# A change to a kernel

A Trainium2 kernel in Tile. Each change is traced through the code before it is run; then its result is given, and at the end why.

## The inputs

From the reference program:

~~~python
D_MODEL = 1024
BATCH = 1
SEQ = 256
DEPTH = 2
RET_HEADS = 4
RET_QK_DIM = D_MODEL // RET_HEADS
RET_V_DIM = 2 * RET_QK_DIM
RET_QK_TOTAL = RET_HEADS * RET_QK_DIM
RET_V_TOTAL = RET_HEADS * RET_V_DIM
RET_IN_COLS = 2 * RET_QK_TOTAL + 2 * RET_V_TOTAL
RET_CHUNK = 128
ROPE_BASE = 10000.0
CONV_WIDTH = 3
D_FF = 7 * D_MODEL // 2
N_EXPERTS = 8
TOP_K = 2
NORM_EPS = 1e-6
kernel_name = "hybrid_retention_shortconv_moe"
_drawn_inputs = setup_inputs
def setup_inputs(seed: int = 0) -> dict:
    key = jax.random.key(seed)
    ks = jax.random.split(key, 24)
    def w(k, shape, fan_in):
        return jax.random.normal(k, shape, jnp.float32) * (fan_in ** -0.5)
    def gain(k):
        return 1.0 + 0.02 * jax.random.normal(k, (D_MODEL,), jnp.float32)
    return {
        "x": jax.random.normal(ks[0], (BATCH, SEQ, D_MODEL), jnp.float32),
        "norm_mix0": gain(ks[1]),
        "ret_w_in": w(ks[2], (D_MODEL, RET_IN_COLS), D_MODEL),
        "ret_w_out": w(ks[3], (RET_V_TOTAL, D_MODEL), RET_V_TOTAL),
        "norm_ffn0": gain(ks[4]),
        "ffn_w_gate": w(ks[5], (D_MODEL, D_FF), D_MODEL),
        "ffn_w_up": w(ks[6], (D_MODEL, D_FF), D_MODEL),
        "ffn_w_down": w(ks[7], (D_FF, D_MODEL), D_FF),
        "norm_mix1": gain(ks[8]),
        "conv_w_in": w(ks[9], (D_MODEL, 3 * D_MODEL), D_MODEL),
        "conv_w": w(ks[10], (CONV_WIDTH, D_MODEL), CONV_WIDTH),
        "conv_w_out": w(ks[11], (D_MODEL, D_MODEL), D_MODEL),
        "norm_ffn1": gain(ks[12]),
        "moe_router": w(ks[13], (D_MODEL, N_EXPERTS), D_MODEL),
        "moe_w_gate": w(ks[14], (N_EXPERTS, D_MODEL, D_FF), D_MODEL),
        "moe_w_up": w(ks[15], (N_EXPERTS, D_MODEL, D_FF), D_MODEL),
        "moe_w_down": w(ks[16], (N_EXPERTS, D_FF, D_MODEL), D_FF),
        "norm_final": gain(ks[17]),
    }
def setup_inputs(seed=0):
    import zlib
    import numpy as np
    out = dict(_drawn_inputs(seed))
    spreads = {}
    factors = {}
    for name, (base, spread) in spreads.items():
        noise = np.random.default_rng([zlib.crc32(name.encode()), seed]).standard_normal(out[name].shape)
        drawn = base * np.exp(spread * noise) if base else spread * noise
        out[name] = __import__('jax').numpy.asarray(drawn.astype(out[name].dtype))
    for name, factor in factors.items():
        out[name] = (out[name] * factor).astype(out[name].dtype)
    return out
~~~

## The kernel

This version passes the check below. Parts that the changes do not touch are left out, as marked.

~~~python
from contextlib import ExitStack
import numpy as np
import concourse.bass as bass
import concourse.tile as tile
from concourse import mybir
F32 = mybir.dt.float32
F32R = mybir.dt.float32r
I32 = mybir.dt.int32
BF16 = mybir.dt.bfloat16
AF = mybir.ActivationFunctionType
OP = mybir.AluOpType
AX = mybir.AxisListType
P = 128
S = 256
D = 1024
NE = 8
NU = 14
EPS = 1e-6
N_DENSE = 90
N_MOE = 3 * NU * NE
NPC = N_DENSE + N_MOE
# ... lines 22 to 32 stand in the diff
    order = list(range(N_DENSE))
    for s in range(NU * NE):
        order += [N_DENSE + 3 * s, N_DENSE + 3 * s + 1]
        if s:
            order.append(N_DENSE + 3 * (s - 1) + 2)
    order.append(N_DENSE + 3 * (NU * NE - 1) + 2)
    return order
class Trunk:
    def __init__(self, ctx, tc, w, x, gT, gfin, convw, router, cst, eoh, out):
        self.ctx, self.tc, self.nc = ctx, tc, tc.nc
        self.w, self.x, self.convw, self.gfin = w, x, convw, gfin
        self.router, self.cst, self.eoh, self.out, self.gT_dram = router, cst, eoh, out, gT
        self.order = consumption_order()
        pool = lambda name, bufs, **k: ctx.enter_context(tc.tile_pool(name=name, bufs=bufs, **k))
        self.rawp = pool("raw", R_BUFS)
        self.hp = pool("wh", H_BUFS)
        self.lp = pool("wl", L_BUFS)
        self.com = pool("common", 1)
        self.sm = pool("small", 4)
        self.accp = pool("acc", 4, space=bass.MemoryType.PSUM)
# ... lines 53 to 69 stand in the diff
        elif j == NPC - 1:
            cuts = LAST_CUTS
        for f in cuts:
# ... lines 73 to 102 stand in the diff
    def split(self, h, l, src, scale=None):
        nc = self.nc
        if scale is None:
            nc.scalar.activation(h, src, AF.Copy)
            nc.vector.tensor_tensor(l, src, h.bitcast(F32), op=OP.subtract)
        else:
            nc.scalar.activation(h, src, AF.Copy, scale=scale)
            nc.vector.scalar_tensor_tensor(l, src, scale, h.bitcast(F32), op0=OP.mult, op1=OP.subtract)
    def splits(self, parts):
        nc = self.nc
        for h, l, src, scale in parts:
            nc.scalar.activation(h, src, AF.Copy, scale=scale)
        for h, l, src, scale in parts:
            nc.vector.scalar_tensor_tensor(l, src, scale, h.bitcast(F32), op0=OP.mult, op1=OP.subtract)
    def setup(self):
# ... lines 118 to 120 left out
        self.gT = self.com.tile([P, 4, 8], F32, name="gT")
        self.mhalf = self.com.tile([P, 1], F32, name="mhalf")
        nc.vector.memset(self.mhalf, -0.5)
        self.junk = self.com.tile([P, 512], BF16, name="junk")
        self.zero = self.com.tile([P, 512], BF16, name="zero")
# ... lines 126 to 139 stand in the diff
            self.nc.tensor.matmul(p, self.zero[:, 0:P], self.zero, start=True, stop=True)
    def late_setup(self):
        nc = self.nc
# ... lines 143 to 146 left out
    def new_xT(self):
        return [self.com.tile([P, 8, 256], F32R, name="xT", bufs=3) for _ in range(2)]
    def powr(self, out, src):
        self.nc.gpsimd.tensor_tensor(out, src, self.mhalf, op=OP.pow)
    def stats(self, tb):
        nc = self.nc
        ss = self.sm.tile([P, 4], F32, name="ss")
        for hf in range(2):
            nc.scalar.activation(self.junk, self.h[:, tb, hf * 512:(hf + 1) * 512], AF.Square,
                                 accum_out=ss[:, hf:hf + 1])
        return self.rstd(ss)
    def rstd(self, ss):
        nc = self.nc
        nc.vector.tensor_tensor(ss[:, 2:3], ss[:, 0:1], ss[:, 1:2], op=OP.add)
        nc.vector.tensor_scalar(ss[:, 2:3], ss[:, 2:3], 1.0 / D, EPS, op0=OP.mult, op1=OP.add)
        r = self.sm.tile([P, 1], F32, name="rs")
        self.powr(r, ss[:, 2:3])
        return r
    def to_T(self, n, xT, gi):
        nc = self.nc
        tb, q = divmod(n, 2)
        p = self.ps().rearrange("p (k t) -> p k t", k=4)
        for k in range(4):
# ... lines 170 to 196 stand in the diff
            for k in range(2):
                kb = 2 * half + k
                self.mm(o[tb], x(0, kb, tb), WH[:, k], kb == 0, False)
                self.mm(o[tb], x(1, kb, tb), WH[:, k], False, False)
# ... lines 201 to 233 stand in the diff
        for p, r in zip(o, rs):
            sg = pool.tile([P, 256], F32, name="sg", bufs=len(o))
            nc.scalar.activation(sg, p[:, 0:256], AF.Silu, scale=r)
# ... lines 237 to 240 left out
    def hid_T(self, pool, hs):
        nc = self.nc
        ntb = len(hs)
        p = self.ps()[:, 0:ntb * 256].rearrange("p (k t) -> p k t", k=2)
        for tb in range(ntb):
            for k in range(2):
                nc.tensor.transpose(p[:, k, tb * P:(tb + 1) * P], hs[tb][:, k * P:(k + 1) * P], self.ident)
        hH = pool.tile([P, 2, ntb * P], F32R, name="hH", bufs=ntb)
        hL = pool.tile([P, 2, ntb * P], F32R, name="hL", bufs=ntb)
        self.split(hH, hL, p)
        return lambda a, k, tb: (hH, hL)[a][:, k, tb * P:(tb + 1) * P]
    def retention(self, base, rp, after):
# ... lines 253 to 260 stand in the diff
        rs, rsq = [], []
        def rotary(o, name):
            a = rp.tile([P, 2, 256], F32, name="tmp", bufs=2)
            b = rp.tile([P, 2, 256], F32, name="tmp", bufs=2)
# ... lines 265 to 270 left out
        def transpose_o(og):
            oT = self.com.tile([P, 2, 4, 256], F32R, name="xT", bufs=3)
            for tb in range(2):
                p = self.ps().rearrange("p (k t) -> p k t", k=4)
                for k in range(4):
                    nc.tensor.transpose(p[:, k], og[tb][:, k * P:(k + 1) * P], self.ident)
                f = (slice(None), slice(None), slice(tb * P, (tb + 1) * P))
                self.split(oT[:, 0][f], oT[:, 1][f], p)
            return [lambda a, k, tb, q=q: oT[:, a, 2 * q + k, tb * P:(tb + 1) * P] for q in range(2)]
        x = lambda a, kb, tb: xT[a][:, kb, tb * P:(tb + 1) * P]
# ... lines 281 to 295 stand in the diff
                    nc.vector.tensor_tensor(r2, r, r, op=OP.mult)
                    nc.vector.tensor_scalar(r2, r2, 1.0 / 512, None, op0=OP.mult)
                    rsq.append(r2)
                self.late_setup()
            else:
                vp = self.gate_up(at, x, 2)
# ... lines 302 to 312 left out
            if hd:
                oT = transpose_o(prev)
            sH = rp.tile([P, 384], F32R, name="sH")
            sL = rp.tile([P, 384], F32R, name="sL")
            def scores():
                sp = self.ps()
                for d in range(2):
# ... lines 320 to 326 stand in the diff
                self.split(sH, sL, sm)
            gps = self.gate_up(at, x, 2, scores)
            at += 2
            sgs = []
            for tb in range(2):
                sg = rp.tile([P, 512], F32, name="tmp", bufs=2)
# ... lines 333 to 335 left out
            for tb in range(2):
# ... lines 337 to 343 left out
                ss = self.sm.tile([P, 4], F32, name="ss")
                nc.scalar.activation(self.junk, o, AF.Square, accum_out=ss[:, 0:1])
                nc.vector.tensor_scalar(ss[:, 1:2], ss[:, 0:1], rsq[tb], EPS, op0=OP.mult, op1=OP.add)
                self.powr(ss[:, 2:3], ss[:, 1:2])
                nc.vector.tensor_tensor(ss[:, 3:4], ss[:, 2:3], rs[tb], op=OP.mult)
                og = rp.tile([P, 512], F32, name="og", bufs=2)
# ... lines 350 to 359 stand in the diff
        x = lambda a, kb, tb: xT[a][:, kb, tb * P:(tb + 1) * P]
        accs = self.banks()
        at = base
        hs = rs = None
        for u in range(NU):
            box = {}
            def mid():
                if hs is not None:
# ... lines 368 to 416 stand in the diff
                nc.vector.tensor_scalar(ys[:, j], u[:, j, 0:256], wc[:, cb, 0:1], None, op0=OP.mult)
                for i in (1, 2):
                    nc.vector.scalar_tensor_tensor(ys[:, j], u[:, j, i:i + 256], wc[:, cb, i:i + 1], ys[:, j],
                                                   op0=OP.mult, op1=OP.add)
# ... lines 421 to 436 stand in the diff
            self.tT = self.com.tile([P, 8, 256], F32, name="xT", bufs=3)
        tb, q = divmod(n, 2)
        p = self.ps().rearrange("p (k t) -> p k t", k=4)
# ... lines 440 to 450 stand in the diff
        nc, tc = self.nc, self.tc
        cm, gR, tT = self.cm, self.gR, self.tT
# ... lines 453 to 469 stand in the diff
            c2 = mp.tile([P, 8, 8], F32, name="c2")
            rank = mp.tile([P, 8], F32, name="rank")
            nc.vector.tensor_tensor(c1, lo, le, op=OP.is_gt)
            nc.vector.tensor_tensor(c2, lo, le, op=OP.is_equal)
            nc.vector.tensor_tensor(c2, c2, tri, op=OP.mult)
# ... lines 475 to 515 stand in the diff
        def gates2():
            nc.vector.tensor_tensor(ex, ex, sel, op=OP.mult)
            nc.vector.tensor_reduce(mx, ex, axis=AX.X, op=OP.add)
# ... lines 519 to 526 left out
        def overflow2():
            p = self.ps()
            self.mm(p[:, 0:1], ones, fr, True, True)
# ... lines 530 to 548 stand in the diff
            for i in range(2):
                for tb in range(2):
                    self.mm(p[:, i:i + 1], t[:, tb, i], rs[tb], tb == 0, tb == 1)
            RS[pr] = mp.tile([P, 2], F32, name="rslot", bufs=2)
            return lambda: nc.vector.tensor_copy(RS[pr], p[:, 0:2])
        def slots(pr):
            t = PS[pr].bitcast(F32)
            p = self.ps()
# ... lines 557 to 563 stand in the diff
                for tb in range(2):
                    self.mm(pg[:, i:i + 1], t[:, tb, i], gts[:, tb, e:e + 1], tb == 0, tb == 1)
            GS[pr] = mp.tile([P, 2], F32, name="gs", bufs=2)
            def ev():
                nc.scalar.activation(PT[pr].rearrange("p e b t -> p (e b t)"), p, AF.Copy)
                nc.vector.tensor_copy(GS[pr], pg[:, 0:2])
# ... lines 570 to 592 stand in the diff
            e, u = divmod(s, NU)
            pr = e // 2
            todo = []
# ... lines 596 to 603 left out
            if e and u in (1, 3):
                todo.append(lambda: scale_y(e - 1, u // 2, accs[e - 1]))
            elif e and u in (2, 4):
# ... lines 607 to 616 stand in the diff
                    todo.append(gather(pr + 1, u - 6))
            return todo
        at = base
        hs = None
        for s in range(NU * NE):
            e, u = divmod(s, NU)
            box = {}
            def mid():
                if hs is not None:
                    box["T"] = self.hid_T(mp, hs)
                box["todo"] = extras(s)
            X = XP[e]
            if s == FALLBACK_AT:
                self.fallback(mp, pos, gts, rs, tH, tL, iota)
            o = self.gate_up(at, lambda a, kb, tb: X[:, kb, a], 1, mid)
            at += 2
# ... lines 633 to 667 stand in the diff
            accs[e] = [self.bank(), self.bank()]
        self.rows(at, T, [accs[e]], ((0, 0), (0, 1)), u == 0, u == NU - 1)
    def fallback(self, mp, pos, gts, rs, tH, tL, iota):
# ... lines 671 to 673 left out
        with tc.If(n > 0), tc.For_i(0, NE, 1) as e:
# ... lines 675 to 678 left out
            for i, src in enumerate((pos, gts)):
                m = mp.tile([P, 2, 8], F32, name="colm")
                nc.vector.tensor_tensor(m, src, oh, op=OP.mult)
                nc.vector.tensor_reduce(col[:, i], m, axis=AX.X, op=OP.add)
            nc.vector.tensor_scalar(col[:, 0], col[:, 0], -128.0, None, op0=OP.add)
# ... lines 684 to 690 stand in the diff
                for i, src in enumerate((tH, tL)):
                    for tb in range(2):
# ... lines 693 to 699 stand in the diff
            nc.vector.tensor_copy(oneT.rearrange("p a t -> p (a t)"), p[:, 0:256])
            pg = self.ps()
            for tb in range(2):
# ... lines 703 to 708 left out
            wt = self.com.tile([P, 2048], F32, name="xT", bufs=3)
            def piece(k):
                nc.sync.dma_start(wt, wm[bass.ds(e, 1), k].rearrange("a p c -> p (a c)"))
                return wt
            for u in range(NU):
                o = self.ps()
                for q in range(2):
# ... lines 716 to 724 stand in the diff
                    nc.tensor.transpose(p[:, k * P:(k + 1) * P], h[:, k * P:(k + 1) * P], self.ident)
                nc.vector.tensor_copy(hT, p[:, 0:256].rearrange("p (a t) -> p a t", a=2))
                t = piece(3 * u + 2).rearrange("p (k c) -> p k c", k=2)
                for k in range(2):
                    for hf in range(2):
                        self.mm(acc[hf], hT[:, k], t[:, k, hf * 512:(hf + 1) * 512],
# ... lines 731 to 737 stand in the diff
                    self.mm(p, oneT[:, tb], ys, True, True)
                    nc.vector.tensor_tensor(self.h[:, tb, f], self.h[:, tb, f], p, op=OP.add)
    def run(self):
        tc = self.tc
        self.setup()
# ... lines 743 to 757 stand in the diff
def body(ctx, tc, *args):
    t = Trunk(ctx, tc, *args)
    ctx.enter_context(tc.manual_schedule())
    t.run()
def constants():
# ... lines 763 to 771 left out
    for hd in range(4):
        lgam = np.log(1.0 - 2.0 ** (-5.0 - hd))
        at = C_MASK + hd * 384
        for jb, cols, o in ((0, i, 0), (1, i[:, P:], 256)):
# ... lines 776 to 785 left out
def pack(ret_w_in, ret_w_out, ffn_w_gate, ffn_w_up, ffn_w_down, conv_w_in, conv_w_out,
         moe_w_gate, moe_w_up, moe_w_down):
    w = np.empty((NPC, P, 2048), np.float32)
    n = [0]
# ... lines 790 to 801 stand in the diff
            for q in range(2):
                r = (hd - 1) * 512 + q * 256
                put(ret_w_out[r:r + 256], 2)
    def gate_up(g, u, k):
        for q in range(2):
            t = w[n[0]].reshape(P, 4, 2, 256)
            for i, m in enumerate((g, u)):
                t[:, :, i] = m[q * 512:(q + 1) * 512, k * 256:(k + 1) * 256].reshape(4, P, 256).transpose(1, 0, 2)
            n[0] += 1
    for u in range(NU + 1):
        if u < NU:
            gate_up(ffn_w_gate, ffn_w_up, u)
        if u:
# ... lines 815 to 821 stand in the diff
    for e in range(NE):
        for u in range(NU):
# ... lines 824 to 849 left out
~~~

## The check

Each version is built for the chip and then run in the instruction-level simulator with its race detector on. The run must end, and the outputs must be finite and agree with the reference within bounds. A version can fail by a data race, a semaphore race, a deadlock, NaN or inf, wrong values, a read of memory that it has not written, or a refusal by the build. The simulator fills memory that was never written with NaN and refuses most reads of bytes that still belong to an earlier tile. Tile gives a tile its slot at its first write; tiles of one tag take their slots in the order in which the code first writes them, while other ready work may be reordered; a deadlock over slots is found when the kernel is built.

## Change 1, to the kernel above

~~~diff
--- before.py
+++ after.py
@@ -22,11 +22,14 @@
 C_ID, C_COS, C_SIN, C_MASK = 0, 128, 384, 640
 C_IOTA, C_LT, C_ONES, C_TRI, C_E = 2176, 2304, 2432, 2560, 2624
 C_ALL = 2640
-R_BUFS = 13
+R_BUFS = 14
 H_BUFS = 4
 L_BUFS = 4
 LA = 2
-WARM = 3
+WARM = 6
+WARM0 = 8
+WARM2 = 3
+FILL = 0
 LAST_CUTS = [slice(c, c + 512) for c in (0, 1024, 512, 1536)]
 FALLBACK_AT = 7 * 14 + 6
 def consumption_order():
@@ -53,17 +56,19 @@
         self.psp = pool("ps", 4, space=bass.MemoryType.PSUM)
         self.raw, self.W = {}, {}
         self.n_dma = self.n_split = 0
+        self.la, self.limit = LA, 2 * NPC - 1
     def ps(self):
         return self.psp.tile([P, 512], F32, name="ps")
     def bank(self):
         return self.accp.tile([P, 512], F32, name="acc")
     def banks(self):
         return [[self.bank(), self.bank()] for _ in range(2)]
-    def dma_next(self):
+    def dma_next(self, t=None):
         j = self.n_dma
         if j >= NPC:
             return
-        t = self.rawp.tile([P, 2048], F32, name="raw")
+        if t is None:
+            t = self.rawp.tile([P, 2048], F32, name="raw")
         cuts = [slice(0, 2048)]
         if j < 2:
             cuts = [slice(0, 1024), slice(1024, 2048)]
@@ -73,30 +78,41 @@
             self.nc.sync.dma_start(t[:, f], self.w[self.order[j]][:, f])
         self.raw[j] = t
         self.n_dma += 1
-    def split_next(self):
+    def split_next(self, later=None):
         n = self.n_split
         j, half = divmod(n, 2)
-        new = lambda: (self.hp.tile([P, 1024], F32R, name="wh"), self.lp.tile([P, 1024], F32R, name="wl"))
+        self.W[n] = h, l = self.hp.tile([P, 1024], F32R, name="wh"), self.lp.tile([P, 1024], F32R, name="wl")
+        self.n_split += 1
         if j == NPC - 1:
-            self.W[n], self.W[n + 1] = new(), new()
-            cuts = LAST_CUTS
-            self.n_split += 2
+            for i in range(2):
+                self.split_h(n, i)
+            return
+        r = self.raw[j][:, half * 1024:(half + 1) * 1024]
+        self.nc.scalar.activation(h, r, AF.Copy)
+        def rest(eng):
+            eng.tensor_tensor(l, r, h.bitcast(F32), op=OP.subtract)
+            if half:
+                self.dma_next()
+        if later is None:
+            rest(self.nc.vector)
         else:
-            self.W[n] = new()
-            cuts = [slice(half * 1024, (half + 1) * 1024)]
-            self.n_split += 1
-        for f in cuts:
-            h, l = self.W[2 * j + f.start // 1024]
-            o = slice(f.start % 1024, f.start % 1024 + f.stop - f.start)
-            r = self.raw[j][:, f]
-            self.nc.scalar.activation(h[:, o], r, AF.Copy)
-            self.nc.vector.tensor_tensor(l[:, o], r, h[:, o].bitcast(F32), op=OP.subtract)
-        if half:
-            self.dma_next()
+            later.append(rest)
+    def quarter(self, n, i):
+        f = slice(i * 512, (i + 1) * 512)
+        h, l = self.W[n]
+        return h[:, f], l[:, f], self.raw[NPC - 1][:, n % 2 * 1024:][:, f]
+    def split_h(self, n, i):
+        h, l, r = self.quarter(n, i)
+        self.nc.scalar.activation(h, r, AF.Copy)
+    def split_l(self, n, i):
+        h, l, r = self.quarter(n, i)
+        self.nc.vector.tensor_tensor(l, r, h.bitcast(F32), op=OP.subtract)
+    def ahead(self, n):
+        while self.n_split <= min(n, self.limit):
+            self.split_next()
     def get(self, piece, half, nk):
         n = 2 * piece + half
-        while self.n_split <= min(n + LA, 2 * NPC - 1):
-            self.split_next()
+        self.ahead(n + self.la)
         return [t.rearrange("p (k c) -> p k c", k=nk) for t in self.W[n]]
     def mm(self, out, lhsT, rhs, start, stop):
         self.nc.tensor.matmul(out, lhsT, rhs, start=start, stop=stop)
@@ -126,14 +142,16 @@
         nc.vector.memset(self.zero, 0.0)
         nc.scalar.activation(self.junk[:, 0:1], self.mhalf, AF.Silu)
         nc.scalar.dma_start(self.ident, self.cst[:, C_ID:C_ID + 128])
+        nc.scalar.dma_start(self.gT, self.gT_dram)
         for tb in range(2):
             for hf in range(2):
                 f = slice(hf * 512, (hf + 1) * 512)
                 nc.sync.dma_start(self.h[:, tb, f], self.x[tb * P:(tb + 1) * P, f])
-        nc.scalar.dma_start(self.gT, self.gT_dram)
-        for _ in range(R_BUFS):
+            if tb == 0:
+                self.dma_next()
+        while self.n_dma < R_BUFS:
             self.dma_next()
-        self.warm(10)
+        self.warm(WARM0)
     def warm(self, n):
         p = self.ps()
         for _ in range(n):
@@ -170,27 +188,26 @@
             kb = 4 * q + k
             nc.tensor.transpose(p[:, k], self.h[:, tb, kb * P:(kb + 1) * P], self.ident)
         t = slice(tb * P, (tb + 1) * P)
-        self.splits([(xT[0][:, 4 * q + k, t], xT[1][:, 4 * q + k, t], p[:, k],
-                      self.gT[:, gi, 4 * q + k:4 * q + k + 1]) for k in range(4)])
+        return lambda: self.splits([(xT[0][:, 4 * q + k, t], xT[1][:, 4 * q + k, t], p[:, k],
+                                     self.gT[:, gi, 4 * q + k:4 * q + k + 1]) for k in range(4)])
     def add(self, n, accs):
         tb, hf = divmod(n, 2)
         hs = self.h[:, tb, hf * 512:(hf + 1) * 512]
         self.nc.vector.tensor_tensor(hs, hs, accs[tb][hf], op=OP.add)
-    def stationary_w(self, piece, xT):
-        W = [self.get(piece, 0, 4), self.get(piece, 1, 4)]
+    def stationary_w(self, piece, xT, early=False):
         o = self.ps().rearrange("p (j t) -> p j t", j=2)
         for j in range(2):
-            c = slice(j * P, (j + 1) * P)
-            for half, (WH, WL) in enumerate(W):
-                for k in range(4):
-                    kb = 4 * half + k
-                    self.mm(o[:, j], WH[:, k, c], xT[0][:, kb], kb == 0, False)
-                    self.mm(o[:, j], WH[:, k, c], xT[1][:, kb], False, False)
-                for k in range(4):
-                    kb = 4 * half + k
-                    self.mm(o[:, j], WL[:, k, c], xT[0][:, kb], False, kb == 7)
+            W = self.get(piece, j, 8)
+            for q in range(2):
+                ks = range(4 * q, 4 * q + 4)
+                if early:
+                    todo = [(a, b, k) for a, b in ((0, 0), (0, 1), (1, 0)) for k in ks]
+                else:
+                    todo = [(a, 0, k) for k in ks for a in range(2)] + [(0, 1, k) for k in ks]
+                for i, (a, b, k) in enumerate(todo):
+                    self.mm(o[:, j], W[b][:, k], xT[a][:, k], q == 0 and i == 0, q == 1 and i == 11)
         return o
-    def gate_up(self, piece, x, ntb, mid=None, late=None):
+    def gate_up(self, piece, x, ntb, mid=None, steps=None, first=2):
         o = [self.ps() for _ in range(ntb)]
         def part(half, tb):
             WH, WL = self.get(piece + half // 2, half % 2, 2)
@@ -201,33 +218,41 @@
             for k in range(2):
                 kb = 2 * half + k
                 self.mm(o[tb], x(0, kb, tb), WL[:, k], False, kb == 7)
-        if late is not None:
-            part(0, 0)
-            part(1, 0)
-            late()
-            part(0, 1)
-            part(1, 1)
-        for half in range(0 if late is None else 2, 4):
+        if steps is not None:
+            self.la = min(LA, H_BUFS - 2, first)
+            for i, (half, tb) in enumerate(((0, 0), (1, 0), (0, 1), (1, 1), (2, 0), (2, 1), (3, 0), (3, 1))):
+                part(half, tb)
+                if i in steps:
+                    steps[i]()
+            self.la = LA
+            return o
+        for half in range(4):
             for tb in range(ntb):
                 part(half, tb)
             if mid is not None and half == 1:
                 mid()
         return o
     ALL = ((0, 0), (0, 1), (1, 0), (1, 1))
-    def rows(self, piece, y, accs, units, first, last):
+    def rows(self, piece, y, accs, units, first, last, mid=None):
         for k in range(2):
+            if k and mid is not None:
+                mid()
             WH, WL = self.get(piece, k, 2)
             for tb, hf in units:
                 self.mm(accs[tb][hf], y(0, k, tb), WH[:, hf], first and k == 0, False)
                 self.mm(accs[tb][hf], y(1, k, tb), WH[:, hf], False, False)
             for tb, hf in units:
                 self.mm(accs[tb][hf], y(0, k, tb), WL[:, hf], False, last and k == 1)
-    def finish(self, piece, y, accs, trans):
-        for n in range(4):
+    def finish(self, piece, y, accs, trans, order=(0, 2, 1, 3), hold=1):
+        self.la = 1
+        for i, n in enumerate(order):
             self.rows(piece, y, accs, (self.ALL[n],), False, True)
+            if i == 1:
+                self.ahead(2 * piece + H_BUFS - 1)
             self.add(n, accs)
-            if n:
-                trans(n - 1)
+            if i >= hold:
+                trans(order[i - hold])
+        self.la = LA
     def swiglu(self, pool, o, rs):
         nc = self.nc
         hs = []
@@ -253,8 +278,8 @@
         nc = self.nc
         xT = self.new_xT()
         cs = rp.tile([P, 2, 256], F32, name="cs")
-        for n in range(2):
-            self.to_T(n, xT, 0)
+        ev = [self.to_T(n, xT, 0) for n in range(2)]
+        ev[0]()
         accs = self.banks()
         cos = cs[:, 0:1].to_broadcast([P, 2, 256])
         sin = cs[:, 1:2].to_broadcast([P, 2, 256])
@@ -281,15 +306,17 @@
         at = base
         prev = oT = None
         for hd in range(4):
-            mask = rp.tile([P, 384], F32, name="mask", bufs=2)
+            mask = rp.tile([P, 384], F32, name="mask")
             nc.scalar.dma_start(mask, self.cst[:, C_MASK + hd * 384:C_MASK + (hd + 1) * 384])
             if hd == 0:
-                def late():
-                    for n in (2, 3):
-                        self.to_T(n, xT, 0)
+                def step1():
+                    self.to_T(2, xT, 0)()
+                    ev[1]()
+                def step3():
+                    self.to_T(3, xT, 0)()
                     nc.scalar.dma_start(cs, self.cst[:, C_COS:C_COS + 512].rearrange("p (a t) -> p a t", a=2))
                     rs.append(self.stats(0))
-                vp = self.gate_up(at, x, 2, None, late)
+                vp = self.gate_up(at, x, 2, None, {1: step1, 3: step3}, 1)
                 rs.append(self.stats(1))
                 for r in rs:
                     r2 = self.sm.tile([P, 1], F32, name="r2")
@@ -320,7 +347,7 @@
                     self.mm(sp[:, 0:256], kT[:, d, 0:P], qT[:, d], d == 0, d == 1)
                 for d in range(2):
                     self.mm(sp[:, 256:384], kT[:, d, P:256], qT[:, d, P:256], d == 0, d == 1)
-                sm = rp.tile([P, 384], F32, name="sm")
+                sm = rp.tile([P, 384], F32, name="tmp", bufs=2)
                 for tb, f in ((0, slice(0, 256)), (1, slice(256, 384))):
                     nc.vector.scalar_tensor_tensor(sm[:, f], sp[:, f], rs[tb], mask[:, f],
                                                    op0=OP.mult, op1=OP.mult)
@@ -350,10 +377,12 @@
                 nc.vector.scalar_tensor_tensor(og, o, ss[:, 3:4], sgs[tb], op0=OP.mult, op1=OP.mult)
                 prev.append(og)
             if hd:
+                old = oT
                 for q in range(2):
-                    self.rows(at + q, oT[q], accs, self.ALL, hd == 1 and q == 0, False)
+                    if hd == 3 and q:
+                        oT = transpose_o(prev)
+                    self.rows(at + q, old[q], accs, self.ALL, hd == 1 and q == 0, False)
                 at += 2
-        oT = transpose_o(prev)
         self.rows(at, oT[0], accs, self.ALL, False, False)
         self.finish(at + 1, oT[1], accs, after)
     def ffn(self, base, fp, xT, after):
@@ -368,49 +397,54 @@
                     box["T"] = self.hid_T(fp, hs)
             if u == 0:
                 rs = []
-                def late():
-                    self.to_T(3, xT, 1)
+                def step1():
+                    self.to_T(3, xT, 1)()
                     rs.append(self.stats(0))
-                o = self.gate_up(at, x, 2, None, late)
+                o = self.gate_up(at, x, 2, None, {1: step1})
                 rs.append(self.stats(1))
             else:
                 o = self.gate_up(at, x, 2, mid)
             at += 2
             hs = self.swiglu(fp, o, rs)
             if u:
-                self.rows(at, box["T"], accs, self.ALL, u == 1, False)
+                def last():
+                    box["last"] = self.hid_T(fp, hs)
+                self.rows(at, box["T"], accs, self.ALL, u == 1, False, last if u == NU - 1 else None)
                 at += 1
-        self.finish(at, self.hid_T(fp, hs), accs, after)
+        self.finish(at, box["last"], accs, after, hold=2)
     def conv(self, base, vp, xT, after):
         nc = self.nc
         wc = vp.tile([P, 8, 3], F32, name="wc")
         nc.scalar.dma_start(wc, self.convw)
-        self.to_T(3, xT, 2)
+        for n in (1, 3):
+            self.to_T(n, xT, 2)()
         accs = self.banks()
-        ups = []
-        for i in range(2):
-            u = vp.tile([P, 2, 258], F32, name=f"u{i}")
-            nc.vector.memset(u[:, :, 0:2], 0.0)
-            ups.append(u)
+        u = vp.tile([P, 2, 258], F32, name="u")
+        nc.vector.memset(u[:, :, 0:2], 0.0)
+        c = u[:, :, 2:258]
         rows = vp.tile([P, 2, 256], F32, name="rows")
         r1 = rows[:, 0:1].to_broadcast([P, 2, 256])
         r2 = rows[:, 1:2].to_broadcast([P, 2, 256])
         at = base
         y = None
+        parts = lambda yT, ys: self.split(yT[0], yT[1], ys)
+        of = lambda yT: lambda a, k, tb: yT[a][:, k, tb * P:(tb + 1) * P]
         for cp in range(4):
-            pc = self.stationary_w(at, xT)
-            if cp == 0:
+            pc = self.stationary_w(at, xT, cp == 0)
+            if cp:
+                parts(y, ys)
+            else:
                 rs = [self.stats(tb) for tb in range(2)]
+                ph = self.stationary_w(at + 1, xT)
                 p = self.ps()
                 for tb in range(2):
                     nc.tensor.transpose(p[:, tb * P:(tb + 1) * P], rs[tb].to_broadcast([P, P]), self.ident)
                 nc.scalar.activation(rows[:, 0], p[:, 0:256], AF.Copy)
                 nc.scalar.activation(rows[:, 1], p[:, 0:256], AF.Square)
-            c = vp.tile([P, 2, 256], F32, name="csb", bufs=2)
             nc.vector.tensor_tensor(c, pc, r2, op=OP.mult)
-            ph = self.stationary_w(at + 1, xT)
-            u = ups[cp % 2]
-            nc.vector.tensor_tensor(u[:, :, 2:258], c, ph, op=OP.mult)
+            if cp:
+                ph = self.stationary_w(at + 1, xT)
+            nc.vector.tensor_tensor(c, c, ph, op=OP.mult)
             ys = vp.tile([P, 2, 256], F32, name="ysb")
             for j in range(2):
                 cb = 2 * cp + j
@@ -421,16 +455,17 @@
             nc.vector.tensor_tensor(ys, ys, r1, op=OP.mult)
             pb = self.stationary_w(at + 2, xT)
             at += 3
-            yb = vp.tile([P, 2, 256], F32, name="yb")
-            nc.vector.tensor_tensor(yb, ys, pb, op=OP.mult)
-            old = y
-            yT = [vp.tile([P, 2, 256], F32R, name=n, bufs=2) for n in ("yH", "yL")]
-            self.split(yT[0], yT[1], yb)
-            y = lambda a, k, tb, yT=yT: yT[a][:, k, tb * P:(tb + 1) * P]
+            nc.vector.tensor_tensor(ys, ys, pb, op=OP.mult)
+            if cp == 3:
+                last = self.com.tile([P, 2, 2, 256], F32R, name="xT", bufs=3)
+                last = [last[:, a] for a in range(2)]
+                parts(last, ys)
             if cp:
-                self.rows(at, old, accs, self.ALL, cp == 1, False)
+                self.rows(at, of(y), accs, self.ALL, cp == 1, False)
                 at += 1
-        self.finish(at, y, accs, after)
+            y = [vp.tile([P, 2, 256], F32R, name=n) for n in ("yH", "yL")] if cp < 3 else last
+        y = of(y)
+        self.finish(at, y, accs, after, (0, 1, 2, 3))
     def plain_T(self, n):
         nc = self.nc
         if n == 0:
@@ -440,11 +475,10 @@
         for k in range(4):
             kb = 4 * q + k
             nc.tensor.transpose(p[:, k], self.h[:, tb, kb * P:(kb + 1) * P], self.ident)
-        dst = self.tT[:, 4 * q:4 * q + 4, tb * P:(tb + 1) * P]
-        if q:
-            nc.vector.tensor_copy(dst, p)
-        else:
-            nc.scalar.activation(dst, p, AF.Copy)
+        nc.scalar.activation(self.tT[:, 4 * q:4 * q + 4, tb * P:(tb + 1) * P], p, AF.Copy)
+        h, tH, tL = (t[:, tb, q * 512:q * 512 + 512] for t in (self.h, self.tH, self.tL))
+        nc.scalar.activation(tH, h, AF.Copy)
+        nc.gpsimd.tensor_tensor(tL, h, tH.bitcast(F32), op=OP.subtract)
         if n == 1:
             self.rs0 = self.stats(0)
     def moe(self, base, mp):
@@ -453,17 +487,16 @@
         iota, LT, ones = (cm[:, c - C_IOTA:c - C_IOTA + 128] for c in (C_IOTA, C_LT, C_ONES))
         tri = cm[:, C_TRI - C_IOTA:C_TRI - C_IOTA + 64].rearrange("p (a b) -> p a b", a=8)
         ebase = cm[:, C_E - C_IOTA:C_E - C_IOTA + 16].rearrange("p (a b) -> p a b", a=2)
-        tH = mp.tile([P, 2, D], F32R, name="tH")
-        tL = mp.tile([P, 2, D], F32R, name="tL")
+        tH, tL = self.tH, self.tL
         small = lambda name, shape: mp.tile([P] + shape, F32, name=name)
         lg, sel, off, pos, gts = (small(n, [2, 8]) for n in ("lg", "sel", "off", "pos", "gts"))
         rs = []
-        pl = [self.ps(), None]
+        pl = [self.bank() for _ in range(2)]
         def logits(tb, q):
             for kb in range(4 * q, 4 * q + 4):
                 self.mm(pl[tb][:, 0:8], tT[:, kb, tb * P:(tb + 1) * P], gR[:, kb], kb == 0, kb == 7)
         def select(tb):
-            nc.vector.tensor_scalar(lg[:, tb], pl[tb][:, 0:8], rs[tb], None, op0=OP.mult)
+            nc.vector.tensor_copy(lg[:, tb], pl[tb][:, 0:8])
             le = lg[:, tb, :, None].to_broadcast([P, 8, 8])
             lo = lg[:, tb, None, :].to_broadcast([P, 8, 8])
             c1 = mp.tile([P, 8, 8], F32, name="c1")
@@ -475,41 +508,21 @@
             nc.vector.tensor_tensor(c1, c1, c2, op=OP.add)
             nc.vector.tensor_reduce(rank, c1, axis=AX.X, op=OP.add)
             nc.vector.tensor_scalar(sel[:, tb], rank, 2.0, None, op0=OP.is_lt)
-        pp = [self.ps(), None]
-        def position(tb):
-            nc.vector.tensor_scalar(off[:, tb], sel[:, tb], -1000.0, 1000.0, op0=OP.mult, op1=OP.add)
-            nc.vector.tensor_tensor(pos[:, tb], off[:, tb], pp[tb][:, 0:8], op=OP.add)
-        def one_hot(pr, t, tb):
-            for i in range(2):
-                e = 2 * pr + i
-                nc.vector.tensor_scalar(t[:, tb, i], iota, pos[:, tb, e:e + 1], None, op0=OP.is_equal)
+        pp = self.bank()
+        def positions():
+            self.mm(pp[:, 8:16], LT, sel[:, 1], False, True)
+            nc.vector.tensor_scalar(off, sel, -1000.0, 1000.0, op0=OP.mult, op1=OP.add)
+            nc.vector.tensor_tensor(pos, off, pp[:, 0:16].rearrange("p (a b) -> p a b", a=2), op=OP.add)
+        def one_hot(pr, t):
+            nc.vector.tensor_tensor(t, iota[:, None, None, :].to_broadcast([P, 2, 2, P]),
+                                    pos[:, :, 2 * pr:2 * pr + 2, None].to_broadcast([P, 2, 2, P]), op=OP.is_equal)
         new_oneh = lambda: mp.tile([P, 2, 2, P], F32R, name="oneh")
         PS = {0: new_oneh()}
-        rs.append(self.rs0)
-        rs.append(self.stats(1))
-        logits(0, 0)
-        logits(0, 1)
-        self.plain_T(3)
-        for tb in range(2):
-            nc.scalar.activation(tH[:, tb], self.h[:, tb], AF.Copy)
-            nc.gpsimd.tensor_tensor(tL[:, tb], self.h[:, tb], tH[:, tb].bitcast(F32), op=OP.subtract)
-        pl[1] = self.ps()
-        logits(1, 0)
-        logits(1, 1)
-        select(0)
-        self.mm(pp[0][:, 0:8], LT, sel[:, 0], True, True)
-        pp[1] = self.ps()
-        self.mm(pp[1][:, 0:8], ones, sel[:, 0], True, False)
-        self.warm(WARM)
-        select(1)
-        self.mm(pp[1][:, 0:8], LT, sel[:, 1], False, True)
-        position(0)
-        one_hot(0, PS[0], 0)
-        position(1)
-        one_hot(0, PS[0], 1)
         mx = small("mx", [2])
         ex = small("ex", [2, 8])
         def gates1():
+            for tb in range(2):
+                nc.vector.tensor_scalar(lg[:, tb], lg[:, tb], rs[tb], None, op0=OP.mult)
             nc.vector.tensor_reduce(mx, lg, axis=AX.X, op=OP.max)
             nc.vector.tensor_tensor(ex, lg, mx[:, :, None].to_broadcast([P, 2, 8]), op=OP.subtract)
             nc.gpsimd.tensor_tensor(ex, ebase, ex, op=OP.pow)
@@ -530,19 +543,25 @@
             self.ovf = mp.tile([P, 1], I32, name="ovf")
             return lambda: nc.vector.tensor_copy(self.ovf, p[:, 0:1])
         PT, XP, GS, RS = {}, {}, {}, {}
-        def gather(pr, kb):
+        def gather_tb(pr, kb, p, tb):
+            for src in (tH, tL):
+                self.mm(p[:, 0:256], src[:, tb, kb * P:(kb + 1) * P], PS[pr][:, tb],
+                        tb == 0 and src is tH, tb == 1 and src is tL)
+        def new_X(e):
+            XP[e] = self.com.tile([P, 8, 2, P], F32R, name="xT", bufs=3)
+        def gathered(pr, kb, p, which):
             if kb == 0:
-                for e in (2 * pr, 2 * pr + 1):
-                    XP[e] = self.com.tile([P, 8, 2, P], F32R, name="xT", bufs=3)
-            t = PS[pr]
+                for i in which:
+                    if 2 * pr + i not in XP:
+                        new_X(2 * pr + i)
+            X = {i: XP[2 * pr + i] for i in which}
+            return lambda: self.splits([(X[i][:, kb, 0], X[i][:, kb, 1], p[:, i * P:(i + 1) * P],
+                                         self.gT[:, 3, kb:kb + 1]) for i in which])
+        def gather(pr, kb, which=(0, 1)):
             p = self.ps()
             for tb in range(2):
-                for src in (tH, tL):
-                    self.mm(p[:, 0:256], src[:, tb, kb * P:(kb + 1) * P], t[:, tb],
-                            tb == 0 and src is tH, tb == 1 and src is tL)
-            X = [XP[2 * pr + i] for i in range(2)]
-            return lambda: self.splits([(X[i][:, kb, 0], X[i][:, kb, 1], p[:, i * P:(i + 1) * P],
-                                         self.gT[:, 3, kb:kb + 1]) for i in range(2)])
+                gather_tb(pr, kb, p, tb)
+            return gathered(pr, kb, p, which)
         def rslot(pr):
             t = PS[pr].bitcast(F32)
             p = self.ps()
@@ -557,7 +576,7 @@
             for i in range(2):
                 for tb in range(2):
                     nc.tensor.transpose(p[:, (2 * i + tb) * P:(2 * i + tb + 1) * P], t[:, tb, i], self.ident)
-            PT[pr] = mp.tile([P, 2, 2, P], F32R, name="onehT", bufs=2)
+            PT[pr] = mp.tile([P, 2, 2, P], F32R, name="onehT")
             pg = self.ps()
             for i in range(2):
                 e = 2 * pr + i
@@ -570,23 +589,48 @@
             return ev
         YS = {}
         def scale_y(e, hf, accs):
-            YS[hf] = [mp.tile([P, 512], F32R, name=n) for n in ("ysH", "ysL")]
+            if hf == 0:
+                t = self.com.tile([P, 2, 2, 512], F32R, name="xT", bufs=3)
+                for i in range(2):
+                    YS[i] = [t[:, i, a] for a in range(2)]
             self.split(YS[hf][0], YS[hf][1], accs[hf], GS[e // 2][:, e % 2:e % 2 + 1])
         def scatter(e, hf):
             f = slice(hf * 512, (hf + 1) * 512)
-            ps = []
-            for tb in range(2):
-                st = PT[e // 2][:, e % 2, tb]
-                p = self.ps()
-                self.mm(p, st, YS[hf][0], True, False)
-                self.mm(p, st, YS[hf][1], False, True)
-                ps.append(p)
+            ps = [self.ps() for _ in range(2)]
+            for a in range(2):
+                for tb in range(2):
+                    self.mm(ps[tb], PT[e // 2][:, e % 2, tb], YS[hf][a], a == 0, a == 1)
             def ev():
                 for tb in range(2):
                     nc.vector.tensor_tensor(self.h[:, tb, f], self.h[:, tb, f], ps[tb], op=OP.add)
             return ev
-        for kb in range(8):
-            gather(0, kb)()
+        rs.append(self.rs0)
+        logits(0, 0)
+        logits(0, 1)
+        self.plain_T(3)
+        logits(1, 0)
+        select(0)
+        logits(1, 1)
+        new_X(0)
+        for _ in range(2):
+            self.dma_next(self.com.tile([P, 2048], F32, name="xT", bufs=3))
+        select(1)
+        self.mm(pp[:, 0:8], LT, sel[:, 0], True, True)
+        self.mm(pp[:, 8:16], ones, sel[:, 0], True, False)
+        self.warm(WARM)
+        later = []
+        self.split_next(later)
+        later.pop()(nc.gpsimd)
+        self.split_next(later)
+        positions()
+        self.warm(WARM2)
+        one_hot(0, PS[0])
+        rs.append(self.stats(1))
+        later.pop()(nc.vector)
+        for kb in range(3):
+            gather(0, kb, (0,))()
+        for kb in range(3, 8):
+            gather(0, kb, (0,))()
         rslot(0)()
         accs = {}
         def extras(s):
@@ -607,10 +651,12 @@
                 todo.append(scatter(e - 1, u // 2 - 1))
             elif e % 2 == 0 and u == 5:
                 todo.append(slots(pr))
+            elif e == 0 and u > 9:
+                todo += [gather(0, 2 * (u - 10) + i, (1,)) for i in range(2)]
             elif e % 2 and pr < 3:
                 if u == 5:
                     PS[pr + 1] = t = new_oneh()
-                    todo += [lambda: one_hot(pr + 1, t, 0), lambda: one_hot(pr + 1, t, 1)]
+                    todo.append(lambda: one_hot(pr + 1, t))
                 elif u > 5:
                     if u == 6:
                         todo.append(rslot(pr + 1))
@@ -633,35 +679,53 @@
             for t in box["todo"]:
                 t()
             hs = self.swiglu(mp, o, [RS[e // 2][:, e % 2:e % 2 + 1]])
+            if s == NU * NE - 1:
+                self.limit = 2 * NPC - 3
             if s:
                 self.moe_down(at, box["T"], s - 1, accs)
                 at += 1
         gfin = self.com.tile([P, D], F32, name="xT", bufs=3)
         nc.gpsimd.dma_start(gfin, bass.AP(tensor=self.gfin.tensor, offset=self.gfin.offset, ap=[[0, P], [1, D]]))
+        n = 2 * NPC - 2
+        self.limit = n + 1
+        self.split_next()
+        self.split_next()
+        self.split_l(n, 0)
+        self.split_l(n + 1, 0)
         T = self.hid_T(mp, hs)
+        self.split_l(n, 1)
+        self.split_l(n + 1, 1)
         last = NE - 1
-        ss = [self.sm.tile([P, 4], F32, name="ss") for _ in range(2)]
-        ev = None
-        for hf in range(2):
-            self.rows(at, T, [accs[last]], ((0, hf),), False, True)
-            scale_y(last, hf, accs[last])
-            if ev:
-                ev()
-                self.squares(ss, 0)
-            ev = scatter(last, hf)
-        ev()
-        self.squares(ss, 1)
+        ss = self.sm.tile([P, 2, 2], F32, name="ss2")
+        y = self.com.tile([P, 2, D], F32, name="xT", bufs=3)
+        cols = [slice(hf * 512, (hf + 1) * 512) for hf in range(2)]
+        def squares(hf):
+            for tb in range(2):
+                nc.scalar.activation(self.junk, self.h[:, tb, cols[hf]], AF.Square, accum_out=ss[:, tb, hf:hf + 1])
+        ev = []
+        self.rows(at, T, [accs[last]], ((0, 0),), False, True)
+        scale_y(last, 0, accs[last])
+        self.rows(at, T, [accs[last]], ((0, 1),), False, True, lambda: ev.append(scatter(last, 0)))
+        ev[0]()
+        scale_y(last, 1, accs[last])
+        squares(0)
         for tb in range(2):
-            r = self.rstd(ss[tb])
-            y = self.com.tile([P, D], F32, name="xT", bufs=3)
+            nc.gpsimd.tensor_tensor(y[:, tb, cols[0]], self.h[:, tb, cols[0]], gfin[:, cols[0]], op=OP.mult)
+        scatter(last, 1)()
+        squares(1)
+        r = self.sm.tile([P, 2], F32, name="rfin")
+        nc.vector.tensor_tensor(r, ss[:, :, 0], ss[:, :, 1], op=OP.add)
+        nc.vector.tensor_scalar(r, r, 1.0 / D, EPS, op0=OP.mult, op1=OP.add)
+        nc.gpsimd.tensor_tensor(r, r, self.mhalf.to_broadcast([P, 2]), op=OP.pow)
+        for tb in range(2):
             for hf in range(2):
-                f = slice(hf * 512, (hf + 1) * 512)
-                nc.vector.scalar_tensor_tensor(y[:, f], self.h[:, tb, f], r, gfin[:, f], op0=OP.mult, op1=OP.mult)
-                nc.sync.dma_start(self.out[tb * P:(tb + 1) * P, f], y[:, f])
-    def squares(self, ss, hf):
-        for tb in range(2):
-            self.nc.scalar.activation(self.junk, self.h[:, tb, hf * 512:(hf + 1) * 512], AF.Square,
-                                      accum_out=ss[tb][:, hf:hf + 1])
+                f = y[:, tb, cols[hf]]
+                if hf:
+                    nc.vector.scalar_tensor_tensor(f, self.h[:, tb, cols[hf]], r[:, tb:tb + 1], gfin[:, cols[hf]],
+                                                   op0=OP.mult, op1=OP.mult)
+                else:
+                    nc.scalar.activation(f, f, AF.Copy, scale=r[:, tb:tb + 1])
+                nc.sync.dma_start(self.out[tb * P:(tb + 1) * P, cols[hf]], f)
     def moe_down(self, at, T, s, accs):
         e, u = divmod(s, NU)
         if u == 0:
@@ -684,7 +748,7 @@
             one = mp.tile([P, 2, P], F32, name="oneh")
             for tb in range(2):
                 nc.vector.tensor_scalar(one[:, tb], iota, col[:, 0, tb:tb + 1], None, op0=OP.is_equal)
-            xT = self.com.tile([P, 10, P], F32, name="xT", bufs=3)
+            xT = self.com.tile([P, 16, P], F32, name="xT", bufs=3)
             hT = xT[:, 8:10]
             for kb in range(8):
                 p = self.ps()
@@ -693,7 +757,7 @@
                         self.mm(p[:, 0:P], src[:, tb, kb * P:(kb + 1) * P].bitcast(F32), one[:, tb],
                                 i == 0 and tb == 0, i == 1 and tb == 1)
                 nc.vector.tensor_scalar(xT[:, kb], p[:, 0:P], self.gT[:, 3, kb:kb + 1], None, op0=OP.mult)
-            oneT = mp.tile([P, 2, P], F32, name="onehT", bufs=2)
+            oneT = xT[:, 14:16]
             p = self.ps()
             for tb in range(2):
                 nc.tensor.transpose(p[:, tb * P:(tb + 1) * P], one[:, tb], self.ident)
@@ -716,9 +780,9 @@
                     t = piece(3 * u + q).rearrange("p (k c) -> p k c", k=4)
                     for k in range(4):
                         self.mm(o, xT[:, 4 * q + k], t[:, k], q == 0 and k == 0, q == 1 and k == 3)
-                sg = mp.tile([P, 256], F32, name="ysH")
+                sg = xT[:, 10:12].rearrange("p a t -> p (a t)")
                 nc.scalar.activation(sg, o[:, 0:256], AF.Silu, scale=gs[:, 1:2])
-                h = mp.tile([P, 256], F32, name="ysL")
+                h = xT[:, 12:14].rearrange("p a t -> p (a t)")
                 nc.vector.scalar_tensor_tensor(h, o[:, 256:512], gs[:, 1:2], sg, op0=OP.mult, op1=OP.mult)
                 p = self.ps()
                 for k in range(2):
@@ -731,7 +795,7 @@
                                 u == 0 and k == 0, u == NU - 1 and k == 1)
             for hf in range(2):
                 f = slice(hf * 512, (hf + 1) * 512)
-                ys = mp.tile([P, 512], F32, name="ysH")
+                ys = xT[:, 10:14].rearrange("p a t -> p (a t)")
                 nc.vector.tensor_scalar(ys, acc[hf], gs[:, 0:1], None, op0=OP.mult)
                 for tb in range(2):
                     p = self.ps()
@@ -743,15 +807,17 @@
         xT = {}
         def after(gi):
             def f(n):
-                if n == 0:
+                if gi not in xT:
                     xT[gi] = self.new_xT()
-                self.to_T(n, xT[gi], gi)
+                self.to_T(n, xT[gi], gi)()
             return f
         pool = lambda name: tc.tile_pool(name=name, bufs=1, reuse_waits="tile")
         with pool("ret") as rp:
             self.retention(0, rp, after(1))
         with pool("ffn") as fp:
             self.ffn(32, fp, xT[1], after(2))
+        tp = self.ctx.enter_context(pool("rows"))
+        self.tH, self.tL = (tp.tile([P, 2, D], F32R, name=n) for n in ("tH", "tL"))
         with pool("conv") as vp:
             self.conv(74, vp, xT[2], self.plain_T)
         self.moe(90, self.ctx.enter_context(pool("moe")))
@@ -790,12 +856,15 @@
     def put(m, nkb):
         w[n[0]].reshape(P, nkb, 2048 // nkb)[:] = m.reshape(nkb, P, 2048 // nkb).transpose(1, 0, 2)
         n[0] += 1
+    def put2(m):
+        w[n[0]].reshape(P, 2, 8, P)[:] = m.reshape(8, P, 2, P).transpose(1, 2, 0, 3)
+        n[0] += 1
     for hd in range(5):
         if hd < 4:
             for q in range(2):
                 put(ret_w_in[q * 512:(q + 1) * 512, 2048 + hd * 512:2048 + (hd + 1) * 512], 4)
-            put(ret_w_in[:, hd * 256:(hd + 1) * 256], 8)
-            put(ret_w_in[:, 1024 + hd * 256:1024 + (hd + 1) * 256], 8)
+            put2(ret_w_in[:, hd * 256:(hd + 1) * 256])
+            put2(ret_w_in[:, 1024 + hd * 256:1024 + (hd + 1) * 256])
             for q in range(2):
                 put(ret_w_in[q * 512:(q + 1) * 512, 4096 + hd * 512:4096 + (hd + 1) * 512], 4)
         if hd:
@@ -815,7 +884,7 @@
             put(ffn_w_down[(u - 1) * 256:u * 256], 2)
     for cp in range(4):
         for o in (1024, 2048, 0):
-            put(conv_w_in[:, o + cp * 256:o + (cp + 1) * 256], 8)
+            put2(conv_w_in[:, o + cp * 256:o + (cp + 1) * 256])
         if 0 < cp:
             put(conv_w_out[(cp - 1) * 256:cp * 256], 2)
     put(conv_w_out[768:1024], 2)
~~~

### Trace

1. Hunks in order.
- Constants: `R_BUFS` 13→14, warm counts.
- `dma_next(t=None)`: may fill a caller's tile. `split_next(later)`, `quarter`, `split_h`, `split_l`, `ahead`, `limit`.
- Setup: DMA order.
- `to_T` returns its evacuation. `stationary_w` reads one half per `j`. `gate_up` takes `steps`; `rows` takes `mid`; `finish` takes `order`, `hold`.
- Retention: `mask` has one slot, `sm` uses tag `tmp`, the last `transpose_o` is earlier.
- FFN: last `hid_T` inside `rows`. Conv: one `u`, in-place products, `last` in tag `xT`.
- MoE: `tH`/`tL` in pool `rows`, logits and positions in `acc` banks, one 4-D one-hot, two weight pieces in tag `xT`, expert 1 gathered later, `YS` in `xT`, one `onehT` slot, new tail.
- Fallback: scratch inside its `xT` tile. Pack: `put2`.

2. Space in conv. raw 14*8192=114688, wh and wl 32768, xT 24576, h 8192, junk and zero 2048, gT/ident/cm/gR about 2752, small tags about 640, mhalf 32: about 185696. `tH`,`tL` add 16384, giving 202080. Conv adds wc 96, u 2080, and rows, ysb, yH, yL at 2048 each: 10368. Total 212448 against about 208 KiB. It fits on the printed tiles. The retention total cannot be formed, since some of its tiles are left out.

3. Does `put2` match `stationary_w`? `m.reshape(8, P, 2, P).transpose(1, 2, 0, 3)` gives [p, j, k, c]; half `j` is 1024 columns viewed as k=8, c=128. `W[b][:, k]` is 128 by 128. Each `j` has 24 matmuls, with start on the first and stop at q=1, i=11. The start for j=1 clears bits, while j=0 is already complete and its data stays. The layout agrees.

4. Weight slots, four each in wh and wl. In `gate_up` with steps and la=2, `get` of n+1 splits to n+3 while n still awaits tb=1: tiles n..n+3 fill four slots. The `get` of n+2 comes after both uses of n. In `finish`, `ahead(2 * piece + H_BUFS - 1)` again reaches 2p+3. Neither needs a fifth.

5. Transposed blocks. Retention order is n=0, then 2 and 1 in `step1`, then 3 in `step3`. Parts (2,0) and (2,1) need n=1 and n=3, both written by then. FFN receives 0,2,1 and adds 3 at step 1. With hold=2, conv receives 0,2 and writes 1,3 itself. Conv's own finish gives 0,1,2 and MoE calls `plain_T(3)`. Every region has a writer before its reader.

6. Conv data. `c` is `u[:, :, 2:258]`; its zero halo stays. `parts(y, ys)` at cp reads the previous `ysb` before the new one is written; `rows(at, of(y), ...)` uses that pair. At cp=3 `last` takes one of the three xT slots, of which xT[2] holds two at most. Order and piece numbers agree with the packing.

7. Routing. `select` ranks unscaled logits; a positive `rs` per token keeps the ranking, and `gates1` scales later. In `pp`, the start for columns 8:16 clears only bits, and columns 0:8 need no more accumulation. `LT` on `sel[:, 1]` then adds to 8:16. The one-hot has three free dimensions with broadcasts, and VectorE reads SBUF only. These values hold.

8. xT slots in MoE, three. tT holds one; pieces 105 and 106 take two; XP[0] is first written after the logits and takes tT's. Piece 105 is consumed at s=5 (pieces 104,105) and 106 in that step's down projection. XP[1] begins at s=10. At e=1 the slots are XP[1], then YS, then XP[2] and XP[3] from u=6. At e=7 the fallback needs two beside XP[7]; YS was last read at u=4. No shortage in this tag. The `onehT` slot is rewritten at even e, u=5, after the scatters at u=2 and 4.

9. Do the borrowed tiles leave the raw tag balanced? Start: after `while self.n_dma < R_BUFS`, `setup` has issued 14 pieces. Each second half calls `self.dma_next()`. After split of j, the pieces j+1..j+14 are held: 14 tiles in 14 slots. After piece 90, n_dma is 105 and raw holds 91..104. The two borrowed calls load 105 and 106 into xT, making n_dma 107. Splitting 91 issues 107, and so on; splitting 104 issues 120, with raw holding 107..120.

10. Splitting 105 runs `self.dma_next()` with t None, so it asks for a raw slot for 121. Piece 105 held an xT slot, so no raw slot was freed. The next release is piece 107's, whose reads come later in the code. Splitting 106 does the same for 122. From there the loop always has 16 pieces outstanding in 14 raw slots; no line skips a call to restore the count.

11. Is that alone fatal? Only the SP queue carries these DMAs. ScalarE and VectorE can split 107 without 121, so the wait can clear if other ready work proceeds. Straight-line code leaves this open.

12. The conditional decides. At s=104, `self.fallback(...)` enters `with tc.If(n > 0), tc.For_i(0, NE, 1) as e` before that step's `gate_up`. Its pieces start at 92+3*103=401. Lookahead has split up to 2*400+1+2=803, so pieces up to 401 are complete and n_dma is 401+17=418, below NPC=426. Raw needs 402..417, 16 tiles. The DMAs of 416 and 417 stand before the If and need the slots of 402 and 403. Split of 402 comes from the `get` calls after the If.

13. An If block is a discrete unit whose instructions do not interleave with those outside. Under `tc.manual_schedule()` work written before it must be placed first, while the two DMAs wait for reads placed after it. The fallback also has its own `nc.sync.dma_start(wt, ...)` behind them on SP. The cycle runs: DMA 416, slot of 402, split after the If, the If, DMA 416. The old code had exactly `R_BUFS` outstanding and never reached this.

14. Tail. `limit` 849 holds back n=850 and 851; both are split once, all four low parts are written before `rows`. gfin, YS and y fill three xT slots. GpSimd operands are in SBUF. The fallback slices 0:8, 8:10, 10:14, 14:16 do not overlap in live use. No second fault appears.

15. Weighing: layouts, values and the xT slots hold; the retention space is unseen. The raw tag is two slots short from piece 121 on, and the If at s=104 turns that shortage into a cycle independent of data. The forecast is a slot deadlock found by the build, with the remaining doubt on how the builder places blocked DMAs around the If.

Verdict before the run: it deadlocks (chance of passing: 42 in 100).

### Result

The version deadlocked.

~~~text
DeadlockException: Deadlock detected!
Tile raw_13397 (needed by I-13398, InstDMACopy from kernel.py::78) is waiting for a slot of tag 'raw' (without tag= or offset=, a tile's tag is its name) of pool 'raw' (bufs=14); all of that tag's slots are held by raw_13010, raw_13033, raw_13062, raw_13093, raw_13116, raw_13151, raw_13179, raw_13202, raw_13231, raw_13259, raw_13282, raw_13317, raw_13345, raw_13368.
If the tiles on a line above must be live at the same time, raise bufs= for their tag or give some of them another tag.
  line 915, in kernel: with tile.TileContext(nc) as tc, ExitStack() as ctx:
~~~

## Trying a fix

Steps 10, 12 and 13 found it. `raw_13397` is the request beyond the 14 holders `raw_13010` to `raw_13368`, likely piece 416 ahead of the If. A repair can skip the refill after splitting 105 and 106, whose tiles came from tag `xT`.

~~~diff
--- before.py
+++ after.py
@@ -58,4 +58,5 @@
         self.n_dma = self.n_split = 0
         self.la, self.limit = LA, 2 * NPC - 1
+        self.lent = set()
     def ps(self):
         return self.psp.tile([P, 512], F32, name="ps")
@@ -70,4 +71,6 @@
         if t is None:
             t = self.rawp.tile([P, 2048], F32, name="raw")
+        else:
+            self.lent.add(j)
         cuts = [slice(0, 2048)]
         if j < 2:
@@ -92,5 +95,5 @@
         def rest(eng):
             eng.tensor_tensor(l, r, h.bitcast(F32), op=OP.subtract)
-            if half:
+            if half and j not in self.lent:
                 self.dma_next()
         if later is None:
~~~

After the split of 104, raw holds 107 to 120. The splits of 105 and 106 now issue nothing, and 107 issues 121 into the slot it frees. At s=104 raw holds 402 to 415, with 401 already split, so no DMA before the If needs a later read. All pieces still load, up to 425. No space is added. What remains is a fault after the If or in the run that the deadlock hid, such as a wrong value or a race. Chance of passing: 80 in 100.

The patched version passed the check.

The pass confirms that skipping the refill after the two lent pieces clears the deadlock, and no further fault showed in the simulator; the patched version was not run on a chip. The patch cures the fault and keeps both early loads. Dropping the two borrowed loads would also restore the balance, but would give up that part of the change. That the waiting tile was piece 416 stays likely, since no run isolated it.

## Why change 1 failed

A refill for which its own ring has no free slot waits until a later read frees one. The rule is that this read must be able to run before anything that waits for the refill. Consuming 105 and 106 freed slots of tag `xT`, so the two raw refills they triggered were such waits. Tile's description of If blocks says that instructions inside are not interleaved with those outside; that work written after the block is not moved ahead of it either comes from `tc.manual_schedule()`, inside which an If keeps its place. Before the change, each refill followed the split that freed a raw slot, so none depended on a read beyond the If.

On a chip. The build stops while the instructions are being ordered, so no program exists and nothing reaches a chip.

The trace in hindsight. Steps 9 to 13 decided it, and step 12's count recounts correctly. Step 11 rightly left straight-line code open; the late ids in the message make it likely that the shortage was carried until the fallback. The result bears out the forecast of a slot deadlock in the raw tag, and the pass of the patched version bears out the miscount as its source. The doubt about how blocked DMAs are placed around the If is settled only in part, since the message does not name the If. Step 2's retention space rested partly on left-out lines; the patched version passed without any change to `R_BUFS` or to a tile, so the space sufficed. No second fault was named, and none showed.

To carry over. When a prefetch borrows a buffer from another tag, check whether consuming it triggers a refill of the original ring for which that ring has no slot. Then compare tiles outstanding with slots just before each runtime If, where a surplus DMA may have to wait for reads placed after the block.
